# A change to a kernel

A Trainium2 kernel in raw Bass. Each change is traced through the code before it is run; then its result is given, and at the end why.

## The inputs

From the reference program:

~~~python
D_MODEL = 1024
BATCH = 1
SEQ = 512
DEPTH = 2
GRID_W = 64
CTX_LEN = 256
MLA_HEADS = 8
MLA_Q_LORA = 256
MLA_KV_LORA = 128
MLA_NOPE = 64
MLA_ROPE = 32
MLA_V = 64
ROPE_BASE = 10000.0
ATTN_QUERY_BLOCK = 128
FNET_GROUPS = 4
FNET_GROUP_DIM = 128
FNET_WIDTH = FNET_GROUPS * FNET_GROUP_DIM
NAT_HEADS = 8
NAT_HEAD_DIM = 64
NAT_WIDTH = NAT_HEADS * NAT_HEAD_DIM
NAT_WIN_H = 8
NAT_WIN_W = 16
N_BRANCHES = 3
IN_SIZES = (MLA_Q_LORA, MLA_KV_LORA, MLA_ROPE, FNET_WIDTH, NAT_WIDTH, NAT_WIDTH, NAT_WIDTH, N_BRANCHES * D_MODEL)
IN_DIM = sum(IN_SIZES)
N_GROUPS = 4
EXPERTS_PER_GROUP = 8
N_EXPERTS = N_GROUPS * EXPERTS_PER_GROUP
TOP_K = 2
D_EXPERT = 512
MOE_BLOCK = 128
LN_EPS = 1e-6
kernel_name = 'hybrid_mla_fnet_natten_hmoe_dit'
~~~

The reference program's inputs, by name, type and shape:

~~~text
x: float32 [1, 512, 1024]
c: float32 [1, 1024]
ctx: float32 [1, 256, 1024]
c_ctx: float32 [1024]
w_ada: float32 [2, 1024, 6144]
b_ada: float32 [2, 6144]
w_in: float32 [2, 1024, 5536]
b_in: float32 [2, 5536]
q_norm_g: float32 [2, 256]
kv_norm_g: float32 [2, 128]
w_uq: float32 [2, 256, 768]
w_uk: float32 [2, 128, 512]
w_uv: float32 [2, 128, 512]
rpb: float32 [2, 8, 15, 31]
w_o_mla: float32 [2, 512, 1024]
w_o_fnet: float32 [2, 512, 1024]
w_o_nat: float32 [2, 512, 1024]
w_out: float32 [2, 1024, 1024]
b_out: float32 [2, 1024]
ln1_g: float32 [2, 1024]
ln1_b: float32 [2, 1024]
w_rg: float32 [2, 1024, 4]
b_rg: float32 [2, 4]
w_re: float32 [2, 1024, 32]
b_re: float32 [2, 32]
w_gate_e: float32 [2, 32, 1024, 512]
w_up_e: float32 [2, 32, 1024, 512]
w_down_e: float32 [2, 32, 512, 1024]
ln2_g: float32 [2, 1024]
ln2_b: float32 [2, 1024]
~~~

## The kernel

This version passes the check below. Parts that the changes do not touch are left out, as marked.

~~~python
from contextlib import ExitStack
import numpy as np
import concourse.bass as bass
# ... lines 4 to 9 stand in the diff
P = 128
D = 1024
DEPTH = 2
SEQ, CTX = 512, 256
TOK = SEQ + CTX
NTILES = TOK // P
CTX_TILES = CTX // P
KD = D // P
GRID_W = 64
ROWS = SEQ // GRID_W
Q_LORA, KV_LORA, ROPE, NOPE, VDIM, HEADS = 256, 128, 32, 64, 64, 8
QK = NOPE + ROPE
GROUPS, GDIM = 4, 128
WIDTH = 512
WIN_H, WIN_W = 8, 16
IN_DIM = Q_LORA + KV_LORA + ROPE + 4 * WIDTH + 3 * D
COL_F = Q_LORA + KV_LORA + ROPE
COL_NQ, COL_NK, COL_NV = COL_F + WIDTH, COL_F + 2 * WIDTH, COL_F + 3 * WIDTH
COL_G = COL_F + 4 * WIDTH
NE, EG, NG = 32, 8, 4
# ... lines 30 to 35 stand in the diff
ALPHA = float((2 * DEPTH) ** 0.25)
MLA_SCALE = float(QK ** -0.5)
# ... lines 38 to 40 left out
C_ID, C_TRI, C_ONE, C_MASK, C_CSD = 0, 128, 256, 384, 448
# ... lines 42 to 47 left out
def shape_constants():
# ... lines 49 to 53 left out
    col = np.arange(GRID_W)
# ... lines 55 to 71 left out
    for half, pos in enumerate((t // GRID_W, t % GRID_W)):
# ... lines 73 to 85 left out
def program(nc, a, out):
    cst_d, dft_d, tok_d, zero_d = a["cst"], a["dft"], a["tok"], a["zeros"]
    h_d = nc.dram_tensor("h_rows", [TOK, D], F32, kind="Internal").ap()
    y_d = nc.dram_tensor("y_slots", [SLOTS, D], F32, kind="Internal").ap()
    slot_d = [nc.dram_tensor(f"slot_tok{n}", [SLOTS, 1], I32, kind="Internal").ap() for n in range(DEPTH)]
    mod_d = nc.dram_tensor("mod_rows", [96, P], F32, kind="Internal").ap()
    RW = 2 * GRID_W - 1
    rep_d = nc.dram_tensor("rpb_rep", [HEADS * 15, GRID_W * RW], F32, kind="Internal").ap()
    with ExitStack() as ctx:
        def sb(name, shape, dt=F32):
            return ctx.enter_context(nc.sbuf_tensor(name, shape, dt))
# ... lines 97 to 102 stand in the diff
            return A[:, o:o + n]
        def ar3(kb, x, y):
            return ar(kb, x * y).rearrange("p (a b) -> p a b", a=x)
        cst = sb("cst", [P, C_END])
        ident = cst[:, C_ID:C_ID + P]
# ... lines 108 to 111 left out
        rms = sb("rms", [P, NTILES, 2])
        ptmp = sb("ptmp", [P, NTILES])
# ... lines 114 to 121 stand in the diff
        mv2 = sb("mv2", [P, NTILES, 2])
        rstd2 = sb("rstd2", [P, NTILES])
# ... lines 124 to 126 left out
        rinv = sb("rinv", [P, 4])
        gT = sb("gT", [P, 3])
# ... lines 129 to 135 stand in the diff
        hT = ar3(32, KD, TOK)
        ofT = ar3(56, 4, TOK)
# ... lines 138 to 142 left out
        XD = ar3(68, NTILES, 1024)
        ucq = ar3(125, NTILES, 384)
# ... lines 145 to 151 stand in the diff
        ta, tb = ar(6, 512), ar(8, 512)
        PR = [ar(12, TOK), ar(15, TOK)]
# ... lines 154 to 168 left out
        brow = ar(128, 36, 288)
        lg = ar(128, 216, 324).rearrange("p (a b) -> p a b", a=NTILES)
# ... lines 171 to 188 stand in the diff
        groups_done = sem("groups_done")
        vec_taken = sem("vec_taken")
# ... lines 191 to 197 left out
        ada_in, dft_in, mla_in = sem("ada_in"), sem("dft_in"), sem("mla_in")
# ... lines 199 to 204 left out
        z_ready = sem("z_ready")
        sig_ready = sem("sig_ready")
        nmax_ready = sem("nmax_ready")
        probs_ready = sem("probs_ready")
# ... lines 209 to 215 stand in the diff
        hT8_ready = sem("hT8_ready")
        h_out = [sem("h_out0"), sem("h_out1")]
        route_v, route_a = sem("route_v"), sem("route_a")
# ... lines 219 to 234 stand in the diff
        g_in = [sem("g_in0"), sem("g_in1")]
# ... lines 236 to 238 left out
        def barrier(name, eng):
            n = ENG.get(name, 0) + 1
            ENG[name] = n
            eng.drain().then_inc(bars[name], 1)
            for other, s in bars.items():
                if other != name:
                    eng.wait_ge(s, n)
# ... lines 246 to 268 left out
            return base + {"h1": 0, "cq": NTILES, "s8": 2 * NTILES, "s12": 2 * NTILES + 2 * len(qtiles(L))}[stage]
        def ZB(L, stage):
            return (2 * NTILES + 1) * L + 1 + {"h1": 0, "cq": NTILES}[stage]
# ... lines 272 to 276 left out
        vgroups, agroups, sgroups = [], [], []
        chunk_used = []
        wo_used = []
        mark = {}
# ... lines 281 to 284 left out
        def _(pe):
# ... lines 286 to 296 left out
            def close(ins, lst):
                ins.then_inc(groups_done, 1)
                st["g"] += 1
                lst.append(st["g"])
# ... lines 301 to 307 left out
            def slot_for(prev):
                return slot[st["s"] % 2]
# ... lines 310 to 333 stand in the diff
                    for half in range(2):
# ... lines 335 to 565 left out
                pe.wait_ge(vec_taken, len(vgroups))
# ... lines 567 to 570 left out
                pe.wait_ge(vec_taken, len(vgroups))
                ps = vec()
                pe.matmul(ps[0:1, 0:NX], ones[0:NE, 0:1], xe[0:NE, 4:4 + NX], start=True, stop=True)
# ... lines 574 to 636 stand in the diff
                with pe.Fori(0, NX) as j:
                    with pe.If(j < count):
                        pe.wait_ge(X["rows"], j * 16 + 16)
                        for half in range(2):
                            for q in range(4):
                                c = 4 * half + q
                                last = pe.transpose(vbank[half][:, q * P:(q + 1) * P], xb[0][:, c * P:(c + 1) * P],
                                                    ident)
# ... lines 645 to 653 stand in the diff
                        for q in range(4):
                            last = pe.transpose(abank[0][:, q * P:(q + 1) * P], am[0][:, q * P:(q + 1) * P], ident)
                        last.then_inc(X["pe"], 1)
# ... lines 657 to 664 stand in the diff
                barrier("pe", pe)
        @block.vector
        def _(dve):
# ... lines 668 to 672 left out
            def take():
                n = st["v"]
                dve.wait_ge(groups_done, vgroups[n])
                st["v"] += 1
                return vbank[n % 2]
# ... lines 678 to 688 left out
            dve.tensor_tensor(csT[:, :, :], csT[:, :, :], crow[:, :, :], ALU.mult).then_inc(cond_ready, 1)
# ... lines 690 to 710 stand in the diff
                    dve.wait_ge(rstd_ready, RB(L, "h1") + t + 1)
                    if t >= 2:
                        dve.wait_ge(groups_done, mark["z_used", L, t - 2, 1])
                    dve.tensor_scalar(z2[t % 2], x_sb[:, t, :], mv[:, t, 0:1], rstd[:, t:t + 1],
                                      ALU.subtract, ALU.mult).then_inc(z_ready, 1)
                dve.wait_ge(mla_in, 16 * NMLA * (L + 1))
                dve.wait_ge(groups_done, mark["dft_done", L])
# ... lines 718 to 828 left out
                for n, t in enumerate(qt):
                    c = 0 if t >= CTX_TILES else 1
                    T = tt8[n % 2]
# ... lines 832 to 841 left out
                    link(dve.tensor_tensor(T, T, rows["ln_g"], ALU.mult))
                    link(dve.tensor_tensor(x_sb[:, t, :], T, rows["ln_b"], ALU.add))
# ... lines 844 to 917 left out
                        cp.then_inc(route_v, 1)
# ... lines 919 to 956 stand in the diff
                with dve.Fori(0, NX) as j:
# ... lines 958 to 968 stand in the diff
                        dve.tensor_copy(yb[0], slot[1][:, :]).then_inc(X["dve"], 1)
                barrier("dve", dve)
                dve.wait_ge(rows12_in, 64 * (L + 1))
                for n, t in enumerate(qt):
                    c = 0 if t >= CTX_TILES else 1
                    T, Y = t12[n % 2], yg[n % 2]
# ... lines 975 to 983 left out
                    link(dve.tensor_tensor(T, T, rows2["ln_g"], ALU.mult))
                    dve.tensor_tensor(x_sb[:, t, :], T, rows2["ln_b"], ALU.add).then_inc(hT8_ready, 1)
                barrier("dve", dve)
        @block.scalar
        def _(act):
            st = {"a": 0, "i": 0}
            def take():
                n = st["a"]
                act.wait_ge(groups_done, agroups[n])
                st["a"] += 1
                return abank[n % 2]
            act.wait_ge(consts_in, 16 * NCONST)
            act.activation(csT[:, :, :], crow[:, :, :], ACT.Sigmoid).then_inc(sig_ready, 1)
            for L in range(DEPTH):
# ... lines 998 to 1008 left out
                for c, (name, dst, blocks) in enumerate((("f", fT, qb), ("nq", nqT, qb), ("nk", nkT, BLOCKS))):
# ... lines 1010 to 1016 stand in the diff
                        for t in qt:
                            for half in range(2):
                                ps = take()
                                act.copy(XD[:, t, half * 512:(half + 1) * 512], ps[:, :]).then_inc(act_taken, 1)
                        for g in range(GROUPS):
                            for o, nn in qb:
                                ps = take()
                                act.copy(ofT[:, g, o:o + nn], ps[:, 0:nn]).then_inc(act_taken, 1)
# ... lines 1025 to 1032 left out
                def attention(nat):
# ... lines 1034 to 1055 left out
                    dst = oT_nat if nat else oT_mla
# ... lines 1057 to 1066 left out
                for jc in range(2):
                    for b in range(3):
                        for m in range(4):
                            for o, nn in qb:
# ... lines 1071 to 1077 stand in the diff
                                    used.append((vec_taken, gate_vec[GS(L) + n]))
# ... lines 1079 to 1089 left out
                nq = len(qt)
# ... lines 1091 to 1122 stand in the diff
                X = extra[L]
                count = act.value_load(ctl[0:1, NX:NX + 1], min_val=0, max_val=NX)
# ... lines 1125 to 1133 stand in the diff
                barrier("act", act)
        @block.gpsimd
        def _(pool):
# ... lines 1137 to 1149 left out
            for L in range(DEPTH):
# ... lines 1151 to 1182 left out
                for jc in range(2):
                    for b in range(3):
                        for m in range(4):
                            for o, nn in qb:
                                if b > 0:
# ... lines 1188 to 1190 left out
                                    dst = mT[:, 4 * jc + m, o:o + nn]
# ... lines 1192 to 1195 left out
                for n, t in enumerate(qt):
# ... lines 1197 to 1204 left out
                    pool.tensor_tensor(h8[n % 2], h8[n % 2], rows[f"sh{c}"], ALU.add).then_inc(hrow_ready, 1)
                pool.wait_ge(route_v, 2 * L + 2)
                pool.wait_ge(slots_zero, 32)
                for k in range(2):
                    for n, t in enumerate(qt):
                        pool.indirect_dma_start(
                            out=slot_d[L][:, :], out_offset=bass.IndirectOffsetOnAxis(ap=dest[:, k, n:n + 1], axis=0),
                            in_=tokid[:, t:t + 1], in_offset=None).then_inc(scat, 16)
# ... lines 1213 to 1231 stand in the diff
                with pool.Fori(0, NX) as j:
                    with pool.If(j < count):
                        pool.wait_ge(X["ids"], j * 16 + 16)
                        pool.sem_inc(X["go"], 1)
                        pool.indirect_dma_start(
                            out=xb[0], out_offset=None, in_=h_d[:, :],
                            in_offset=bass.IndirectOffsetOnAxis(ap=idx_x[:, 0:1], axis=0)).then_inc(X["rows"], 16)
                barrier("pool", pool)
                for n, t in enumerate(qt):
                    if n >= 2:
                        pool.wait_ge(hT8_ready, before(L) + n - 1)
                    for k in range(2):
                        pool.indirect_dma_start(
                            out=yg[n % 2][k], out_offset=None, in_=y_d[:, :],
                            in_offset=bass.IndirectOffsetOnAxis(ap=dest[:, k, n:n + 1], axis=0)
# ... lines 1247 to 1250 left out
        def _(sp):
# ... lines 1252 to 1262 left out
            w_in, b_in = a["w_in"], a["b_in"]
# ... lines 1264 to 1268 left out
            for L in range(DEPTH):
                if L == 0:
                    for n in range(DEPTH):
                        sp.dma_start(slot_d[n].rearrange("(p c) o -> p (c o)", p=P), zero_d).then_inc(slots_zero, 16)
                    sp.wait_ge(yz_ready, 1)
                    sp.dma_start(y_d[XBASE:SLOTS, :].rearrange("(b p) d -> p b d", p=P),
                                 ar(124, D).unsqueeze(1).to_broadcast([P, NX, D])).then_inc(y_zero, 16)
                    sp.dma_start(x_sb[:, CTX_TILES:NTILES, :], a["x"].rearrange("b (t p) d -> p (b t) d", p=P)
# ... lines 1277 to 1284 stand in the diff
                             ).then_inc(rpb_in, 16)
# ... lines 1286 to 1289 left out
                sp.wait_ge(bias_ready, L + 1)
# ... lines 1291 to 1300 stand in the diff
                load_chunk(w_in[L, :, COL_NK:COL_NK + 512])
                sp.wait_ge(groups_done, mark["dft_done", L])
                broadcast(brq[:, 0:384], b_in[L, 0:384]).then_inc(mla_in, 16)
                broadcast(brq[:, 384:896], b_in[L, COL_NV:COL_NV + 512]).then_inc(mla_in, 16)
# ... lines 1305 to 1321 left out
                with nc.allow_non_contiguous_dma("diagonals of the position bias"):
                    for h in range(HEADS):
                        if h >= 2:
                            sp.wait_ge(nmax_ready, IB[L] + ITEMS[L] + per * (h - 1))
                        for rr in range(2):
                            src = bass.AP(rep_d.tensor, (h * 15 + 1 - rr) * GRID_W * RW + 63,
# ... lines 1328 to 1347 left out
                def mod_row(dst, v, part):
                    src = bass.AP(mod_d.tensor, v * 6 * D + part * D, [[0, P], [1, D]])
# ... lines 1350 to 1361 left out
                for n, t in enumerate(qtiles(L)):
                    sp.wait_ge(hrow_ready, before(L) + n + 1)
                    sp.dma_start(h_d[t * P:(t + 1) * P, :], h8[n % 2]).then_inc(h_out[n % 2], 16)
                for b in range(2):
                    sp.wait_ge(h_out[b], 8 * before(L + 1))
                barrier("sp", sp)
# ... lines 1368 to 1412 stand in the diff
                barrier("sp", sp)
# ... lines 1414 to 1431 left out
~~~

## The check

Each version is built for the chip and then run in the instruction-level simulator with its race detector on. The run must end, and the outputs must be finite and agree with the reference within bounds. A version can fail by a data race, a semaphore race, a deadlock, NaN or inf, wrong values, a read of memory that it has not written, or a refusal by the build. The simulator fills memory that was never written with NaN and refuses most reads of bytes that still belong to an earlier tile.

## Change 1, to the kernel above

~~~diff
--- before.py
+++ after.py
@@ -4,6 +4,7 @@
 from concourse import mybir
 F32 = mybir.dt.float32
 I32 = mybir.dt.int32
+F32R = mybir.dt.float32r
 ALU = mybir.AluOpType
 ACT = mybir.ActivationFunctionType
 AX_X = mybir.AxisListType.X
@@ -30,6 +31,8 @@
 FE = 512
 MAXB = TOK // P
 NX = (2 * TOK) // (P + 1)
+RAW, RING = 6, 4
+UNITS = 6 * NE
 XBASE = NE * P
 SLOTS = XBASE + NX * P
 EPS = 1e-6
@@ -97,6 +100,7 @@
         def sem(name):
             return ctx.enter_context(nc.semaphore(name))
         KB = 256
+        arena_at = (nc.sbuf_base + 31) // 32 * 32
         A = sb("arena", [P, 167 * KB])
         def ar(kb, n, off=0):
             o = int(kb * KB) + off
@@ -114,8 +118,8 @@
         tokid = sb("tokid", [P, NTILES], I32)
         csT = sb("csT", [P, KD, 2])
         crow = sb("crow", [P, KD, 2])
-        modT = sb("modT", [P, 2, 48])
-        bT = sb("bT", [P, 88])
+        modT = sb("modT", [P, 2, 16])
+        bT = sb("bT", [P, 40])
         stat = sb("stat", [P, NTILES, 2, 6])
         mv = sb("mv", [P, NTILES, 2])
         rstd = sb("rstd", [P, NTILES])
@@ -129,7 +133,7 @@
         wtok = sb("wtok", [P, NTILES, 2])
         dest = sb("dest", [P, 2, NTILES], I32)
         ctl = sb("ctl", [P, NX + 1], I32)
-        idb = sb("idb", [P, 2], I32)
+        ids = sb("ids", [P, NE], I32)
         idx_x = sb("idx_x", [P, 1], I32)
         xe = sb("xe", [P, 4 + NX + P])
         W = [ar3(0, KD, 512), ar3(16, KD, 512)]
@@ -145,7 +149,8 @@
         sq = ar(144.5, 384)
         z2 = [ar(157, D), ar(161, D)]
         brq = ar(141, 896)
-        ada_rows, rpb_z, mod_rows = ar(120, P), ar(121, P), ar(122, P)
+        bin_rows, rpb_z, mod_rows = ar(120, P), ar(121, P), ar(122, P)
+        bada, mod_sb = ar(68, 6 * D), ar(92, 6 * D)
         o_mla, o_nat = ar3(125, NTILES, 512), ar3(137, NTILES, 512)
         qT = [ar(0, TOK), ar(3, TOK)]
         kT = [ar(149, TOK), ar(152, TOK)]
@@ -171,18 +176,25 @@
         rt = ar(128, 480, 540).rearrange("p (a b) -> p a b", a=NTILES)
         oh = ar(128, 384, 1020).rearrange("p (k a b) -> p k a b", k=2, a=NTILES)
         em = ar(128, 192, 1404).rearrange("p (a b) -> p a b", a=NTILES)
-        wg = [ar3(0, KD, FE), ar3(16, KD, FE)]
-        wu = [ar3(32, KD, FE), ar3(48, KD, FE)]
-        wd = [ar3(64, 4, D), ar3(80, 4, D)]
-        xb = [ar(96, D), ar(100, D)]
-        xbT = [ar3(104, KD, P), ar3(108, KD, P)]
-        sgm = [ar(112, FE), ar(114, FE)]
-        am = [ar(116, FE), ar(118, FE)]
-        aT = [ar3(120, 4, P), ar3(122, 4, P)]
-        yb = [ar(124, D), ar(128, D)]
-        rows2 = {n: ar(132 + 4 * k, D) for k, n in enumerate(["ln_g", "ln_b", "gf0", "gf1"])}
-        yg = [[ar(148, D), ar(152, D)], [ar(156, D), ar(160, D)]]
-        t12 = [ar(96, D), ar(100, D)]
+        def rd3(kb, x, y):
+            t = nc.alloc_sbuf_tensor_at(f"round{kb}", [P, x * y], F32R, offset=arena_at + 1024 * kb)
+            return t[:, :].rearrange("p (a b) -> p a b", a=x)
+        raw = [ar3(8 * r, 4, 512) for r in range(RAW)]
+        whi = [rd3(48 + 16 * r, 4, 512) for r in range(RING)]
+        wlo = [rd3(56 + 16 * r, 4, 512) for r in range(RING)]
+        xb = [ar(112, D), ar(116, D)]
+        xTh = [rd3(120, KD, P), rd3(124, KD, P)]
+        xTl = [rd3(128, KD, P), rd3(132, KD, P)]
+        aTh = [rd3(136, 4, P), rd3(138, 4, P)]
+        aTl = [rd3(140, 4, P), rd3(142, 4, P)]
+        sgm = ar(144, FE)
+        am = [ar(146, FE), ar(148, FE)]
+        yb = [ar(150, D), ar(154, D)]
+        wg, wu, wd = ar3(0, KD, FE), ar3(16, KD, FE), ar3(32, 4, D)
+        xbT, aT = ar3(48, KD, P), ar3(52, 4, P)
+        rows2 = {n: ar(56 + 4 * k, D) for k, n in enumerate(["ln_g", "ln_b", "gf0", "gf1"])}
+        yg = [[ar(72, D), ar(76, D)], [ar(80, D), ar(84, D)]]
+        t12 = [ar(88, D), ar(92, D)]
         slot = [ctx.enter_context(nc.psum_tensor(f"slot{n}", [P, 1024], F32)) for n in range(2)]
         vbank = [ctx.enter_context(nc.psum_tensor(f"vbank{n}", [P, 512], F32)) for n in range(2)]
         abank = [ctx.enter_context(nc.psum_tensor(f"abank{n}", [P, 512], F32)) for n in range(2)]
@@ -209,7 +221,7 @@
         perm_ready = sem("perm_ready")
         bias_in = [sem("bias_in0"), sem("bias_in1")]
         bias_ready = sem("bias_ready")
-        mod_out = sem("mod_out")
+        mod_out, mod_back = sem("mod_out"), sem("mod_back")
         pool_sum = sem("pool_sum")
         t_ready = sem("t_ready")
         hrow_ready = sem("hrow_ready")
@@ -219,16 +231,17 @@
         scat = sem("scatter_done")
         slots_zero = sem("slots_zero")
         bars = {e: sem(f"phase_{e}") for e in ("pe", "dve", "act", "pool", "sp")}
-        ids_in = [sem("ids_in0"), sem("ids_in1")]
+        ids_in = sem("ids_in")
         rows_got = [sem("rows_got0"), sem("rows_got1")]
-        wgu_in = [sem("wgu_in0"), sem("wgu_in1")]
-        wd_in = [sem("wd_in0"), sem("wd_in1")]
-        xt_done, gu_done, at_done, dn_done = sem("xt_done"), sem("gu_done"), sem("at_done"), sem("dn_done")
-        xT_ready, sgm_ready, am_ready, aT_ready = sem("xT_ready"), sem("sgm_ready"), sem("am_ready"), sem("aT_ready")
-        amid = sem("am_half")
+        raw_in = [sem(f"raw_in{r}") for r in range(RAW)]
+        hi_ready, lo_ready = sem("hi_ready"), sem("lo_ready")
+        unit_used = sem("unit_used")
+        xt_done, at_done = sem("xt_done"), sem("at_done")
+        xh_ready, xl_ready = sem("xh_ready"), sem("xl_ready")
+        ah_ready, al_ready = sem("ah_ready"), sem("al_ready")
+        sgm_ready, am_ready, amid = sem("sgm_ready"), sem("am_ready"), sem("am_half")
         y_ready = sem("y_ready")
         yz_ready, y_zero = sem("yz_ready"), sem("y_zero")
-        gather_go = sem("gather_go")
         y_stored = [sem("y_stored0"), sem("y_stored1")]
         extra = [{k: sem(f"x{n}_{k}") for k in ("ids", "rows", "w", "pe", "dve", "act", "y", "end", "go")} for n in range(DEPTH)]
         amid2 = [sem("x0_mid"), sem("x1_mid")]
@@ -310,24 +323,21 @@
             pe.wait_ge(consts_in, 16 * NCONST)
             for L in range(DEPTH):
                 qt, qb = qtiles(L), qblocks(L)
-                pe.wait_ge(ada_in, 32 * (L + 1))
+                pe.wait_ge(ada_in, 48 * (L + 1))
                 ps = vec()
-                last = pe.transpose(ps[:, 0:88], ada_rows[0:88, :], ident[0:88, 0:88])
+                last = pe.transpose(ps[:, 0:40], bin_rows[0:40, :], ident[0:40, 0:40])
                 close(last, vgroups)
                 pe.wait_ge(cond_ready, 1)
                 for j in range(12):
                     w = chunk()
                     ps = vec()
-                    for m in range(4):
-                        for k in range(KD):
-                            last = pe.matmul(ps[:, 2 * m:2 * m + 2], w[:, k, m * P:(m + 1) * P], csT[:, k, :],
-                                             start=(k == 0), stop=(k == KD - 1))
+                    for k in range(KD):
+                        last = pe.matmul(ps[0:2, :], csT[:, k, :], w[:, k, :], start=(k == 0), stop=(k == KD - 1))
                     close(last, vgroups)
                     chunk_end()
-                pe.wait_ge(z_ready, ZB(L, "h1"))
+                pe.wait_ge(mod_back, 32 * (L + 1))
                 ps = vec()
-                close(pe.transpose(ps[0:96, 0:P], modT[:, :, :].rearrange("p v j -> p (v j)"), ident), vgroups)
-                mark["mod", L] = len(vgroups)
+                close(pe.transpose(ps[:, 0:32], mod_rows[0:32, :], ident[0:32, 0:32]), vgroups)
                 barrier("pe", pe)
                 for n, t in enumerate(range(NTILES)):
                     pe.wait_ge(z_ready, ZB(L, "h1") + n + 1)
@@ -574,63 +584,68 @@
                 close(pe.matmul(ps[0:1, NX:NX + 1], xe[0:NE, 0:1], ones[0:NE, 0:1], start=True, stop=True),
                       vgroups)
                 barrier("pe", pe)
-                EB = NE * L
-                def XT(b, i, k):
-                    pe.wait_ge(rows_got[b], (k + (NE // 2 * L + 1)) * 16)
+                EB, UB = NE * L, UNITS * L
+                def XT(b, i):
+                    pe.wait_ge(rows_got[b], 16 * (NE // 2 * L) + 16 if isinstance(i, int) and i < 2
+                               else (i - b) * 8 + 16 * (NE // 2 * L + 1))
                     for half in range(2):
                         if not (isinstance(i, int) and 2 * EB + 2 * i + half - 1 <= 0):
-                            pe.wait_ge(xT_ready, i * 2 + (2 * EB + half - 1))
+                            pe.wait_ge(xl_ready, i * 2 + (2 * EB + half - 1))
                         for q in range(4):
                             c = 4 * half + q
                             last = pe.transpose(vbank[half][:, q * P:(q + 1) * P], xb[b][:, c * P:(c + 1) * P], ident)
                         last.then_inc(xt_done, 1)
-                def GU(b, i, k):
-                    pe.wait_ge(xT_ready, i * 2 + (2 * EB + 2))
-                    pe.wait_ge(wgu_in[b], (k + (NE // 2 * L + 1)) * 32)
+                def unit(n0, it, parts, out_ap, first, final):
+                    pe.wait_ge(lo_ready, it * 12 + (n0 + UB + 1))
+                    for k, (ph, pl) in enumerate(parts):
+                        for m, (st_, w) in enumerate(((ph, whi[n0 % RING]), (ph, wlo[n0 % RING]),
+                                                      (pl, whi[n0 % RING]))):
+                            last = pe.matmul(out_ap, st_, w[:, k, :], start=(first and k == 0 and m == 0),
+                                             stop=(final and k == 3 and m == 2))
+                    last.then_inc(unit_used, 1)
+                def gate_or_up(n0, it, b, which):
+                    for kh in range(2):
+                        parts = [(xTh[b][:, 4 * kh + k, :], xTl[b][:, 4 * kh + k, :]) for k in range(4)]
+                        unit(n0 + kh, it, parts, slot[0][:, which * FE:(which + 1) * FE], kh == 0, kh == 1)
+                def GU_wait(b, i):
+                    pe.wait_ge(xl_ready, i * 2 + (2 * EB + 2))
                     if not (isinstance(i, int) and EB + i <= 0):
                         pe.wait_ge(am_ready, i + EB)
-                    for ww, o in ((wg[b], 0), (wu[b], FE)):
-                        for c in range(KD):
-                            last = pe.matmul(slot[0][:, o:o + FE], xbT[b][:, c, :], ww[:, c, :],
-                                             start=(c == 0), stop=(c == KD - 1))
-                    last.then_inc(gu_done, 1)
                 def AT(b, i):
                     pe.wait_ge(am_ready, i + (EB + 1))
                     if not (isinstance(i, int) and EB + i <= 0):
-                        pe.wait_ge(aT_ready, i + EB)
+                        pe.wait_ge(al_ready, i + EB)
                     for q in range(4):
                         last = pe.transpose(abank[0][:, q * P:(q + 1) * P], am[b][:, q * P:(q + 1) * P], ident)
                     last.then_inc(at_done, 1)
-                def DN(b, i, k):
-                    pe.wait_ge(aT_ready, i + (EB + 1))
-                    pe.wait_ge(wd_in[b], (k + (NE // 2 * L + 1)) * 16)
+                def DN(n0, it, b, i):
+                    pe.wait_ge(al_ready, i + (EB + 1))
                     if not (isinstance(i, int) and EB + i <= 0):
                         pe.wait_ge(y_ready, i + EB)
-                    for half in range(2):
-                        for q in range(4):
-                            last = pe.matmul(slot[1][:, half * 512:(half + 1) * 512], aT[b][:, q, :],
-                                             wd[b][:, q, half * 512:(half + 1) * 512], start=(q == 0), stop=(q == 3))
-                    last.then_inc(dn_done, 1)
-                XT(0, 0, 0)
-                GU(0, 0, 0)
-                XT(1, 1, 0)
-                def pair(it):
-                    GU(1, it * 2 + 1, it)
-                    XT(0, it * 2 + 2, it + 1)
-                    AT(0, it * 2)
-                    DN(0, it * 2, it)
-                    GU(0, it * 2 + 2, it + 1)
-                    XT(1, it * 2 + 3, it + 1)
-                    AT(1, it * 2 + 1)
-                    DN(1, it * 2 + 1, it)
-                pair(0)
+                    parts = [(aTh[b][:, k, :], aTl[b][:, k, :]) for k in range(4)]
+                    for ch in range(2):
+                        unit(n0 + ch, it, parts, slot[1][:, ch * 512:(ch + 1) * 512], True, True)
+                def step(n0, it, i, b, turn):
+                    GU_wait(b, i)
+                    gate_or_up(n0, it, b, 0)
+                    AT(1 - b, i - 1)
+                    gate_or_up(n0 + 2, it, b, 1)
+                    if turn:
+                        XT(1 - b, i + 1)
+                    DN(n0 + 4, it, 1 - b, i - 1)
+                XT(0, 0)
+                GU_wait(0, 0)
+                gate_or_up(0, 0, 0, 0)
+                gate_or_up(2, 0, 0, 1)
+                XT(1, 1)
+                step(4, 0, 1, 1, True)
+                step(10, 0, 2, 0, True)
                 with pe.Fori(1, NE // 2 - 1) as it:
-                    pair(it)
-                GU(1, NE - 1, NE // 2 - 1)
-                AT(0, NE - 2)
-                DN(0, NE - 2, NE // 2 - 1)
+                    step(4, it, it * 2 + 1, 1, True)
+                    step(10, it, it * 2 + 2, 0, True)
+                step(UNITS - 8, 0, NE - 1, 1, False)
                 AT(1, NE - 1)
-                DN(1, NE - 1, NE // 2 - 1)
+                DN(UNITS - 2, 0, 1, NE - 1)
                 barrier("pe", pe)
                 X = extra[L]
                 count = pe.value_load(ctl[0:1, NX:NX + 1], min_val=0, max_val=NX)
@@ -645,9 +660,9 @@
                         last.then_inc(X["pe"], 1)
                         pe.wait_ge(X["dve"], j * 3 + 1)
                         pe.wait_ge(X["w"], j * 48 + 48)
-                        for ww, o in ((wg[0], 0), (wu[0], FE)):
+                        for ww, o in ((wg, 0), (wu, FE)):
                             for c in range(KD):
-                                last = pe.matmul(slot[0][:, o:o + FE], xbT[0][:, c, :], ww[:, c, :],
+                                last = pe.matmul(slot[0][:, o:o + FE], xbT[:, c, :], ww[:, c, :],
                                                  start=(c == 0), stop=(c == KD - 1))
                         last.then_inc(X["pe"], 1)
                         pe.wait_ge(X["dve"], j * 3 + 2)
@@ -657,8 +672,8 @@
                         pe.wait_ge(X["act"], j * 2 + 2)
                         for half in range(2):
                             for q in range(4):
-                                last = pe.matmul(slot[1][:, half * 512:(half + 1) * 512], aT[0][:, q, :],
-                                                 wd[0][:, q, half * 512:(half + 1) * 512],
+                                last = pe.matmul(slot[1][:, half * 512:(half + 1) * 512], aT[:, q, :],
+                                                 wd[:, q, half * 512:(half + 1) * 512],
                                                  start=(q == 0), stop=(q == 3))
                         last.then_inc(X["pe"], 1)
                 barrier("pe", pe)
@@ -690,21 +705,21 @@
             for L in range(DEPTH):
                 qt, qb = qtiles(L), qblocks(L)
                 ps = take()
-                dve.tensor_copy(bT[:, :], ps[:, 0:88]).then_inc(vec_taken, 1)
-                dve.wait_ge(vec_taken, st["v"])
+                dve.tensor_copy(bT[:, :], ps[:, 0:40]).then_inc(vec_taken, 1)
+                dve.wait_ge(ada_in, 48 * (L + 1))
                 for j in range(12):
                     ps = take()
-                    dve.tensor_tensor(
-                        modT[:, :, 4 * j:4 * j + 4], ps[:, 0:8].rearrange("p (m v) -> p v m", v=2),
-                        bT[:, 4 * j:4 * j + 4].unsqueeze(1).to_broadcast([P, 2, 4]), ALU.add).then_inc(vec_taken, 1)
+                    cols = slice(j * 512, (j + 1) * 512)
+                    dve.tensor_tensor(mod_sb[0:2, cols], ps[0:2, :], bada[0:2, cols], ALU.add).then_inc(vec_taken, 1)
                 dve.wait_ge(vec_taken, st["v"])
-                dve.tensor_scalar(modT[:, :, 8:16], modT[:, :, 8:16], 1.0, None, ALU.add)
-                dve.tensor_scalar(modT[:, :, 32:40], modT[:, :, 32:40], 1.0, None, ALU.add).then_inc(z_ready, 1)
-                ps = take()
-                dve.tensor_copy(mod_rows[0:96, :], ps[0:96, 0:P]).then_inc(vec_taken, 1)
+                dve.tensor_scalar(mod_sb[0:2, D:2 * D], mod_sb[0:2, D:2 * D], 1.0, None, ALU.add)
+                dve.tensor_scalar(mod_sb[0:2, 4 * D:5 * D], mod_sb[0:2, 4 * D:5 * D], 1.0, None, ALU.add
+                                  ).then_inc(z_ready, 1)
                 dve.wait_ge(rpb_in, 16 * (L + 1))
                 dve.tensor_scalar(rpb_z[0:HEADS * 15, 48:79], rpb_z[0:HEADS * 15, 48:79], 1.0 / NAT_SCALE, None,
                                   ALU.mult).then_inc(bias_ready, 1)
+                ps = take()
+                dve.tensor_copy(modT[:, :, :].rearrange("p v j -> p (v j)"), ps[:, 0:32]).then_inc(vec_taken, 1)
                 barrier("dve", dve)
                 for t in range(NTILES):
                     moments(x_sb[:, t, :], t, mv).then_inc(stats_ready, 1)
@@ -919,38 +934,52 @@
                 ps = take()
                 dve.tensor_copy(ctl[0:1, 0:NX + 1], ps[0:1, 0:NX + 1]).then_inc(vec_taken, 1)
                 barrier("dve", dve)
-                EB = NE * L
-                def XTc(b, i):
+                EB, UB = NE * L, UNITS * L
+                def lower(n0, it):
+                    dve.wait_ge(hi_ready, it * 12 + (n0 + UB + 1))
+                    dve.tensor_tensor(wlo[n0 % RING][:, :, :], raw[n0 % RAW][:, :, :],
+                                      whi[n0 % RING][:, :, :].bitcast(F32), ALU.subtract).then_inc(lo_ready, 1)
+                def XTl(b, i):
                     for half in range(2):
-                        dve.wait_ge(xt_done, i * 2 + (2 * EB + half + 1))
-                        dve.tensor_copy(xbT[b][:, 4 * half:4 * half + 4, :].rearrange("p a b -> p (a b)"),
-                                        vbank[half][:, :]).then_inc(xT_ready, 1)
-                def SW(b, i):
+                        dve.wait_ge(xh_ready, i * 2 + (2 * EB + half + 1))
+                        dst = xTl[b][:, 4 * half:4 * half + 4, :].rearrange("p a b -> p (a b)")
+                        up = xTh[b][:, 4 * half:4 * half + 4, :].rearrange("p a b -> p (a b)")
+                        dve.tensor_tensor(dst, vbank[half][:, :], up.bitcast(F32), ALU.subtract
+                                          ).then_inc(xl_ready, 1)
+                def ATl(b, i):
+                    dve.wait_ge(ah_ready, i + (EB + 1))
+                    dve.tensor_tensor(aTl[b][:, :, :].rearrange("p a b -> p (a b)"), abank[0][:, :],
+                                      aTh[b][:, :, :].rearrange("p a b -> p (a b)").bitcast(F32), ALU.subtract
+                                      ).then_inc(al_ready, 1)
+                def SW(n_up, it, b, i):
                     dve.wait_ge(sgm_ready, i + (EB + 1))
-                    dve.tensor_tensor(am[b], slot[0][:, 0:FE], sgm[b], ALU.mult).then_inc(amid, 1)
+                    dve.tensor_tensor(am[b], slot[0][:, 0:FE], sgm, ALU.mult).then_inc(amid, 1)
                     dve.wait_ge(amid, i + (EB + 1))
+                    dve.wait_ge(unit_used, it * 12 + (n_up + UB + 1))
                     dve.tensor_tensor(am[b], slot[0][:, FE:2 * FE], am[b], ALU.mult).then_inc(am_ready, 1)
-                def YC(b, i, k):
-                    dve.wait_ge(dn_done, i + (EB + 1))
-                    if not (isinstance(k, int) and NE // 2 * L + k <= 0):
-                        dve.wait_ge(y_stored[b], k * 16 + 8 * NE * L)
-                    dve.tensor_copy(yb[b], slot[1][:, :]).then_inc(y_ready, 1)
-                XTc(0, 0)
-                SW(0, 0)
-                XTc(1, 1)
-                def pair(it):
-                    SW(1, it * 2 + 1)
-                    XTc(0, it * 2 + 2)
-                    YC(0, it * 2, it)
-                    SW(0, it * 2 + 2)
-                    XTc(1, it * 2 + 3)
-                    YC(1, it * 2 + 1, it)
-                pair(0)
+                def step(n0, it, i, b, turn):
+                    lower(n0 + 4, it)
+                    lower(n0 + 5, it)
+                    ATl(1 - b, i - 1)
+                    lower(n0 + 6, it)
+                    lower(n0 + 7, it)
+                    SW(n0 + 3, it, b, i)
+                    if turn:
+                        XTl(1 - b, i + 1)
+                        lower(n0 + 8, it)
+                        lower(n0 + 9, it)
+                XTl(0, 0)
+                for n in range(8):
+                    lower(n, 0)
+                SW(3, 0, 0, 0)
+                XTl(1, 1)
+                step(4, 0, 1, 1, True)
+                step(10, 0, 2, 0, True)
                 with dve.Fori(1, NE // 2 - 1) as it:
-                    pair(it)
-                SW(1, NE - 1)
-                YC(0, NE - 2, NE // 2 - 1)
-                YC(1, NE - 1, NE // 2 - 1)
+                    step(4, it, it * 2 + 1, 1, True)
+                    step(10, it, it * 2 + 2, 0, True)
+                step(UNITS - 8, 0, NE - 1, 1, False)
+                ATl(1, NE - 1)
                 barrier("dve", dve)
                 X = extra[L]
                 count = dve.value_load(ctl[0:1, NX:NX + 1], min_val=0, max_val=NX)
@@ -958,11 +987,11 @@
                     with dve.If(j < count):
                         dve.wait_ge(X["pe"], j * 4 + 1)
                         for half in range(2):
-                            last = dve.tensor_copy(xbT[0][:, 4 * half:4 * half + 4, :].rearrange("p a b -> p (a b)"),
+                            last = dve.tensor_copy(xbT[:, 4 * half:4 * half + 4, :].rearrange("p a b -> p (a b)"),
                                                    vbank[half][:, :])
                         last.then_inc(X["dve"], 1)
                         dve.wait_ge(X["act"], j * 2 + 1)
-                        dve.tensor_tensor(am[1], slot[0][:, 0:FE], sgm[0], ALU.mult).then_inc(amid2[L], 1)
+                        dve.tensor_tensor(am[1], slot[0][:, 0:FE], sgm, ALU.mult).then_inc(amid2[L], 1)
                         dve.wait_ge(amid2[L], j + 1)
                         dve.tensor_tensor(am[0], slot[0][:, FE:2 * FE], am[1], ALU.mult).then_inc(X["dve"], 1)
                         dve.wait_ge(X["pe"], j * 4 + 4)
@@ -1010,7 +1039,7 @@
                     for m in range(4):
                         for o, nn in blocks:
                             ps = take()
-                            col = 48 + 4 * c + m
+                            col = 4 * c + m
                             act.activation(dst[:, m, o:o + nn], ps[:, 0:nn], ACT.Identity,
                                            bias=bT[:, col:col + 1], scale=1.0).then_inc(act_taken, 1)
                     if name == "f":
@@ -1071,7 +1100,7 @@
                                 ps = take()
                                 if n >= 2:
                                     act.wait_ge(*used[n - 2])
-                                col = 64 + 8 * b + 4 * jc + m
+                                col = 16 + 8 * b + 4 * jc + m
                                 act.activation(sg[n % 2][:, 0:nn], ps[:, 0:nn], ACT.Sigmoid, bias=bT[:, col:col + 1],
                                                scale=1.0).then_inc(act_taken, 1)
                                 if b == 0:
@@ -1091,32 +1120,57 @@
                 act.activation(lg[:, 0:nq, 0:NG], lg[:, 0:nq, 0:NG], ACT.Exp)
                 act.activation(rt[:, 0:nq, 12:13], rt[:, 0:nq, 12:13], ACT.Exp).then_inc(route_a, 1)
                 barrier("act", act)
-                EB = NE * L
-                def SG(b, i):
-                    act.wait_ge(gu_done, i + (EB + 1))
-                    act.activation(sgm[b], slot[0][:, 0:FE], ACT.Sigmoid).then_inc(sgm_ready, 1)
-                def ATc(b, i):
+                EB, UB = NE * L, UNITS * L
+                def upper(n0, it):
+                    act.wait_ge(raw_in[n0 % RAW], it * 32 + 16 * (n0 // RAW + UNITS // RAW * L + 1))
+                    if not (isinstance(it, int) and n0 + 12 * it < RING):
+                        act.wait_ge(unit_used, it * 12 + (n0 + UB + 1 - RING))
+                    act.copy(whi[n0 % RING][:, :, :], raw[n0 % RAW][:, :, :]).then_inc(hi_ready, 1)
+                def XTh(b, i):
+                    for half in range(2):
+                        act.wait_ge(xt_done, i * 2 + (2 * EB + half + 1))
+                        act.copy(xTh[b][:, 4 * half:4 * half + 4, :].rearrange("p a b -> p (a b)"),
+                                 vbank[half][:, :]).then_inc(xh_ready, 1)
+                def ATh(b, i):
                     act.wait_ge(at_done, i + (EB + 1))
-                    act.copy(aT[b].rearrange("p a b -> p (a b)"), abank[0][:, :]).then_inc(aT_ready, 1)
-                def ST(b, i):
+                    act.copy(aTh[b][:, :, :].rearrange("p a b -> p (a b)"), abank[0][:, :]).then_inc(ah_ready, 1)
+                def SG(n_gate, it):
+                    act.wait_ge(unit_used, it * 12 + (n_gate + UB + 1))
+                    act.activation(sgm, slot[0][:, 0:FE], ACT.Sigmoid).then_inc(sgm_ready, 1)
+                def Y(n_down, it, b, i, k):
+                    act.wait_ge(unit_used, it * 12 + (n_down + UB + 1))
+                    if not (isinstance(k, int) and NE // 2 * L + k <= 0):
+                        act.wait_ge(y_stored[b], k * 16 + 8 * NE * L)
+                    act.copy(yb[b], slot[1][:, :]).then_inc(y_ready, 1)
                     act.wait_ge(y_ready, i + (EB + 1))
                     act.dma_start(y_d[bass.ds(i * P, P), :], yb[b]).then_inc(y_stored[b], 16)
-                SG(0, 0)
-                def pair(it):
-                    SG(1, it * 2 + 1)
-                    ATc(0, it * 2)
-                    ST(0, it * 2)
-                    SG(0, it * 2 + 2)
-                    ATc(1, it * 2 + 1)
-                    ST(1, it * 2 + 1)
-                pair(0)
+                def step(n0, it, i, b, k, turn):
+                    upper(n0 + 4, it)
+                    upper(n0 + 5, it)
+                    ATh(1 - b, i - 1)
+                    SG(n0 + 1, it)
+                    upper(n0 + 6, it)
+                    upper(n0 + 7, it)
+                    if turn:
+                        XTh(1 - b, i + 1)
+                        upper(n0 + 8, it)
+                        upper(n0 + 9, it)
+                    Y(n0 + 5, it, 1 - b, i - 1, k)
+                XTh(0, 0)
+                for n in range(6):
+                    upper(n, 0)
+                SG(1, 0)
+                upper(6, 0)
+                upper(7, 0)
+                XTh(1, 1)
+                step(4, 0, 1, 1, 0, True)
+                step(10, 0, 2, 0, 0, True)
                 with act.Fori(1, NE // 2 - 1) as it:
-                    pair(it)
-                SG(1, NE - 1)
-                ATc(0, NE - 2)
-                ST(0, NE - 2)
-                ATc(1, NE - 1)
-                ST(1, NE - 1)
+                    step(4, it, it * 2 + 1, 1, it, True)
+                    step(10, it, it * 2 + 2, 0, it, True)
+                step(UNITS - 8, 0, NE - 1, 1, NE // 2 - 1, False)
+                ATh(1, NE - 1)
+                Y(UNITS - 1, 0, 1, NE - 1, NE // 2 - 1)
                 for b in range(2):
                     act.wait_ge(y_stored[b], 8 * NE * (L + 1))
                 barrier("act", act)
@@ -1125,9 +1179,9 @@
                 with act.Fori(0, NX) as j:
                     with act.If(j < count):
                         act.wait_ge(X["pe"], j * 4 + 2)
-                        act.activation(sgm[0], slot[0][:, 0:FE], ACT.Sigmoid).then_inc(X["act"], 1)
+                        act.activation(sgm, slot[0][:, 0:FE], ACT.Sigmoid).then_inc(X["act"], 1)
                         act.wait_ge(X["pe"], j * 4 + 3)
-                        act.copy(aT[0].rearrange("p a b -> p (a b)"), abank[0][:, :]).then_inc(X["act"], 1)
+                        act.copy(aT.rearrange("p a b -> p (a b)"), abank[0][:, :]).then_inc(X["act"], 1)
                         act.wait_ge(X["dve"], j * 3 + 3)
                         act.dma_start(y_d[bass.ds(j * P + XBASE, P), :], yb[0]).then_inc(X["y"], 16)
                 barrier("act", act)
@@ -1213,19 +1267,14 @@
                 pool.wait_ge(scat, 32 * (before(L) + nq))
                 barrier("pool", pool)
                 EB = NE * L
-                def gather(b, i, k):
-                    pool.wait_ge(ids_in[b], (k + (NE // 2 * L + 1)) * 16)
-                    if not (isinstance(i, int) and i < 2):
-                        pool.wait_ge(xt_done, i * 2 + (2 * EB - 2))
-                    pool.sem_inc(gather_go, 1)
+                pool.wait_ge(ids_in, 16 * (L + 1))
+                for i in range(NE):
+                    if i >= 2:
+                        pool.wait_ge(xt_done, 2 * (EB + i - 1))
                     pool.indirect_dma_start(
-                        out=xb[b], out_offset=None, in_=h_d[:, :],
-                        in_offset=bass.IndirectOffsetOnAxis(ap=idb[:, b:b + 1], axis=0)).then_inc(rows_got[b], 16)
-                gather(0, 0, 0)
-                gather(1, 1, 0)
-                with pool.Fori(1, NE // 2) as it:
-                    gather(0, it * 2, it)
-                    gather(1, it * 2 + 1, it)
+                        out=xb[i % 2], out_offset=None, in_=h_d[:, :],
+                        in_offset=bass.IndirectOffsetOnAxis(ap=ids[:, i:i + 1], axis=0)
+                    ).then_inc(rows_got[i % 2], 16)
                 barrier("pool", pool)
                 X = extra[L]
                 count = pool.value_load(ctl[0:1, NX:NX + 1], min_val=0, max_val=NX)
@@ -1277,8 +1326,9 @@
                                  ).then_inc(consts_in, 16)
                     sp.dma_start(x_sb[:, 0:CTX_TILES, :], a["ctx"].rearrange("b (t p) d -> p (b t) d", p=P)
                                  ).then_inc(consts_in, 16)
-                sp.dma_start(ada_rows[0:48, :], a["b_ada"][L].rearrange("(j p) -> j p", p=P)).then_inc(ada_in, 16)
-                sp.dma_start(ada_rows[48:88, :], b_in[L, COL_F:IN_DIM].rearrange("(j p) -> j p", p=P)
+                for v_ in range(2):
+                    sp.dma_start(bada[v_:v_ + 1, :], a["b_ada"][L].rearrange("(o n) -> o n", o=1)).then_inc(ada_in, 16)
+                sp.dma_start(bin_rows[0:40, :], b_in[L, COL_F:IN_DIM].rearrange("(j p) -> j p", p=P)
                              ).then_inc(ada_in, 16)
                 sp.wait_ge(rpb_zero, L + 1)
                 sp.dma_start(rpb_z[0:HEADS * 15, 48:79], a["rpb"][L].rearrange("h r c -> (h r) c")
@@ -1291,10 +1341,12 @@
                 sp.dma_start(rep_d.rearrange("r (c w) -> r c w", w=RW),
                              rpb_z[0:HEADS * 15, 0:RW].unsqueeze(1).to_broadcast([HEADS * 15, GRID_W, RW])
                              ).then_inc(rep_out, 16)
-                sp.wait_ge(vec_taken, mark["mod", L])
-                sp.dma_start(mod_d, mod_rows[0:96, :]).then_inc(mod_out, 16)
+                sp.wait_ge(z_ready, ZB(L, "h1"))
+                sp.dma_start(mod_d.rearrange("(v j) p -> v (j p)", v=2), mod_sb[0:2, :]).then_inc(mod_out, 16)
+                sp.wait_ge(mod_out, 16 * (L + 1))
+                for v_ in range(2):
+                    sp.dma_start(mod_rows[16 * v_:16 * v_ + 16, :], mod_d[48 * v_:48 * v_ + 16, :]).then_inc(mod_back, 16)
                 sp.wait_ge(rep_out, 16 * (L + 1))
-                sp.wait_ge(mod_out, 16 * (L + 1))
                 sp.wait_ge(y_zero, 16)
                 barrier("sp", sp)
                 sp.dma_start(dft, dft_d).then_inc(dft_in, 16)
@@ -1368,45 +1420,49 @@
                 wgf = a["w_gate_e"].rearrange("l e d f -> (l e d) f")
                 wuf = a["w_up_e"].rearrange("l e d f -> (l e d) f")
                 wdf = a["w_down_e"].rearrange("l e f d -> (l e f) d")
-                def weights(sems, b, e, inc_wd):
-                    s_gu, s_d = sems
-                    at = (e + L * NE)
-                    sp.dma_start(wg[b], wgf[bass.ds(at * D, D), :].rearrange("(k p) f -> p k f", p=P)
-                                 ).then_inc(s_gu, 16)
-                    sp.dma_start(wu[b], wuf[bass.ds(at * D, D), :].rearrange("(k p) f -> p k f", p=P)
-                                 ).then_inc(s_gu, 16)
-                    inc_wd()
-                    sp.dma_start(wd[b], wdf[bass.ds(at * FE, FE), :].rearrange("(k p) f -> p k f", p=P)
-                                 ).then_inc(s_d, 16)
-                EB = NE * L
-                def load(b, i, k):
-                    first = isinstance(i, int) and i < 2
-                    if not first:
-                        sp.wait_ge(rows_got[b], (k + NE // 2 * L) * 16)
-                    sp.dma_start(idb[:, b:b + 1], slot_d[L][bass.ds(i * P, P), :]).then_inc(ids_in[b], 16)
-                    if not first:
-                        sp.wait_ge(gu_done, i + (EB - 1))
-                    def down_free():
-                        if not first:
-                            sp.wait_ge(dn_done, i + (EB - 1))
-                    weights((wgu_in[b], wd_in[b]), b, i, down_free)
-                load(0, 0, 0)
-                load(1, 1, 0)
+                sp.dma_start(ids[:, :], slot_d[L][0:XBASE, :].rearrange("(e p) o -> p (e o)", p=P), allow_slow_non_contiguous=True
+                             ).then_inc(ids_in, 16)
+                def load_unit(n0, it):
+                    if not (isinstance(it, int) and n0 + 12 * it < RAW):
+                        sp.wait_ge(lo_ready, it * 12 + (n0 + UNITS * L + 1 - RAW))
+                    if n0 < 4:
+                        i, c = 0, n0
+                    elif n0 >= UNITS - 2:
+                        i, c = NE, n0 - UNITS + 6
+                    else:
+                        i, c = it * 2 + (1 + (n0 - 4) // 6), (n0 - 4) % 6
+                    dst = raw[n0 % RAW]
+                    if c < 4:
+                        w = wgf if c < 2 else wuf
+                        src = w[bass.ds(i * D + (L * NE * D + (c % 2) * 512), 512), :]
+                    else:
+                        src = wdf[bass.ds(i * FE + (L * NE - 1) * FE, FE), (c - 4) * 512:(c - 3) * 512]
+                    sp.dma_start(dst, src.rearrange("(k p) f -> p k f", p=P)).then_inc(raw_in[n0 % RAW], 16)
+                for n in range(16):
+                    load_unit(n, 0)
+                with sp.Fori(1, NE // 2 - 1) as it:
+                    for n in range(4, 16):
+                        load_unit(n, it)
+                for n in range(UNITS - 8, UNITS):
+                    load_unit(n, 0)
+                barrier("sp", sp)
+                X = extra[L]
                 broadcast(rows2["ln_g"], a["ln2_g"][L]).then_inc(rows12_in, 16)
                 broadcast(rows2["ln_b"], a["ln2_b"][L]).then_inc(rows12_in, 16)
                 for v_ in range(2):
                     mod_row(rows2[f"gf{v_}"], v_, 5).then_inc(rows12_in, 16)
-                with sp.Fori(1, NE // 2) as it:
-                    load(0, it * 2, it)
-                    load(1, it * 2 + 1, it)
-                barrier("sp", sp)
-                X = extra[L]
                 count = sp.value_load(ctl[0:1, NX:NX + 1], min_val=0, max_val=NX)
                 with sp.Fori(0, NX) as j:
                     with sp.If(j < count):
                         e = sp.value_load(ctl[0:1, bass.ds(j, 1)], min_val=0, max_val=NE - 1)
                         sp.dma_start(idx_x[:, 0:1], slot_d[L][bass.ds(j * P + XBASE, P), :]).then_inc(X["ids"], 16)
-                        weights((X["w"], X["w"]), 0, e, lambda: None)
+                        at = e + L * NE
+                        sp.dma_start(wg, wgf[bass.ds(at * D, D), :].rearrange("(k p) f -> p k f", p=P)
+                                     ).then_inc(X["w"], 16)
+                        sp.dma_start(wu, wuf[bass.ds(at * D, D), :].rearrange("(k p) f -> p k f", p=P)
+                                     ).then_inc(X["w"], 16)
+                        sp.dma_start(wd, wdf[bass.ds(at * FE, FE), :].rearrange("(k p) f -> p k f", p=P)
+                                     ).then_inc(X["w"], 16)
                         sp.wait_ge(X["y"], j * 16 + 16)
                         sp.sem_inc(X["end"], 1)
                 barrier("sp", sp)
~~~

### Trace

1. The diff in order.
- Constants: `F32R`, `RAW, RING = 6, 4`, `UNITS = 192`.
- `arena_at` is taken before the arena is allocated.
- `modT` shrinks to 16 columns per vector, `bT` to 40, and `idb` becomes `ids [P, 32]`.
- `bada` (68–92 KB) and `mod_sb` (92–116) are new; `mod_rows` is now DMA-filled.
- The MoE arena is relaid: raw units 0–48, hi/lo rings 48–112, `xb` 112–120, split activations 120–144, `sgm`, `am`, `yb` up to 158.
- The semaphores are replaced.
- PE: the modulation matmul gives rows, and MoE runs in units of three float32r products.
- DVE makes the low parts; ACT makes the high parts and stores.
- Pool gathers statically; SP streams units and loads `rows2` after a barrier.

2. Modulation values. `ps[0:2, :]` is `csT[:, k, :]` against `w[:, k, :]`: M=2, N=512, one bank. Chunk j lands in `mod_sb[0:2, 512j:512j+512]`. Row v of `mod_d` viewed `(v j) p -> v (j p)` then has the old layout, 48 rows of 128 per vector. The +1 covers D:2D (j 8–15) and 4D:5D (j 32–39), as before. `mod_rows` takes rows 0–15 and 48–63, and the transpose gives `modT[p, 16v + j]`. Left-out readers of `modT` are not printed; the two parts kept are the first shift and scale.

3. Modulation order. `bada` comes from two DMAs and `bin_rows` from a third, all on `ada_in`; PE and DVE both wait 48(L+1), the full sum. Could SP and DVE block each other? DVE raises `z_ready`, then does the rpb scaling and raises `bias_ready`, and only then takes the transpose. SP passes `bias_ready`, then waits `z_ready`, stores, waits `mod_out`, and loads with `mod_back`. PE waits 32(L+1) there. DVE's take comes after everything SP needs, so no cycle exists. The `mod_d` store is waited on before its reread, as the Trainium skill's DMA page demands of dependent DMAs. `mod_sb` is drained before the SP barrier.

4. Bias columns. `b_in[COL_F:]` is 5120 = 40×128. The old offset 48 becomes 0 and 64 becomes 16, matching both ACT edits. ACT's `bT` read is past a barrier, and the DVE read of `bT` that the removed wait guarded is gone.

5. Unit numbering. Units 0–3 are expert 0's gate and up. For n0=4, it=0: i=1, c=0. For n0=8: c=4, rows `1*FE + (L*32-1)*FE`, which is expert 0's down. n0=10 gives i=2. In a middle trip, it=7, n0=15: unit 99, i=16, c=5, so the down of expert 15, as `DN(n0+4, it, 1-b, i-1)` in step(10) uses. At the end, 184 gives i=31, c=0; 190 gives i=32, c=4, so expert 31. The loop 1..14 covers units 16–183. Since 12 divides by 6 and by 4, slot indices depend on n0 alone.

6. Raw ring. Load n waits `lo_ready >= n-5`, meaning `lower(n-6)` is complete. That in turn waited `hi_ready` of n-6, so both readers are done. Unit 6 overwrites raw[0] after lower 0. `raw_in` for n=19, it=14 (unit 187): 14*32+16*(3+1)=512 = 16*(187//6+1), correct. One load per slot is outstanding.

7. Hi/lo ring. `upper(n)` waits `unit_used >= n-3`, so unit n-4 has been consumed; `lower(n)` follows through `hi_ready`. PE waits `lo_ready >= n+1` before reading either. The skips for n<4 and n<6 in L=1 lie behind barriers.

8. Does the prologue deadlock? PE needs low parts 0–3 only. ACT's `upper(4)`, `upper(5)` need units 0 and 1; `SG(1,0)` needs 2 used; `upper(6)`, `upper(7)` need units 2 and 3. DVE's lowers 4–7 follow ACT, then `SW` needs `sgm_ready`. `XT(1,1)` needs `xl_ready` 1 and 2, already reached. Then `GU_wait(1,1)` needs 4 and `am_ready` 1, both supplied by DVE. No cycle.

9. Steady step, n0=4, i=1. PE runs 4, 5, AT(0), 6, 7, XT(2), 8, 9. ACT runs upper 8, 9 (units 4, 5), ATh, SG(5), upper 10, 11 (units 6, 7), XTh, upper 12, 13 (units 8, 9), Y(9). DVE runs lower 8, 9, ATl(0), lower 10, 11, SW(7), XTl, lower 12, 13. Unit 8 needs `al_ready` 1 and `lo_ready` 9, both ahead of upper 12. Y needs unit 9 only. The last step 184 ends at upper 191 and Y(191), so no unit is skipped or doubled.

10. PSUM. Gate fills bank 0 of `slot[0]`, up bank 1. SG reads bank 0 after unit n0+1 while PE writes bank 1; a different bank is safe by the Trainium skill's PSUM page, and each `start` clears only its own bank. DVE's second `SW` read waits for n0+3. The next gate write waits `am_ready`. `vbank[half]` is read by ACT, then DVE through `xh_ready`, and rewritten only at `xl_ready >= 2i+half-1`. `abank[0]` is ordered by `ah_ready` and `al_ready`, `slot[1]` by `y_ready`.

11. Single `sgm`: is it overwritten early? SG(i) waits for gate units that PE ran after `am_ready >= i`, so SW(i-1) has read it. `am[b]`: DVE's `ATl(i-1)` precedes `SW(i)`, and it follows AT(i-1), hence AT(i-2). `aTh[b]`: ACT passed Y(i-2) before ATh(i-1), so DN(i-3) is done. `xTh` for i+1 comes after SG saw expert i's units. All closed.

12. Gathers. Row i waits `xt_done >= 2(EB+i-1)`, exactly XT(i-2). PE's `rows_got` at i=2, b=0: 16+16=32; i=31, b=1: 240+16=256. `y_stored` at k=15 waits 240 in L=0, fifteen prior stores. `ids` is loaded after the scatter barrier and guarded by `ids_in`.

13. Legality. High parts are written by ACT as float32r and low parts by DVE as float32r; the bitcast reads the same bytes. Each DVE op has at most one PSUM tensor. Three products lose only lo·lo, so precision stays near fp32. The `round` names are distinct and span 48–144, inside the arena if `nc.sbuf_base` is its start; that builder behaviour is not printed.

14. Later phases. SP keeps its barrier count: one after streaming, two after the extras. `rows2` at 56–72 is loaded after the first, clear of `wg`, `wu`, `wd`, `xbT`, `aT` (0–54) and of `xb` upward. `yg` and `t12` (72–96) are used after the next barrier.

15. Forecast. No printed wait or index fails. The riskiest access is the aliased hi/lo ring, closed by `act.wait_ge(unit_used, it * 12 + (n0 + UB + 1 - RING))`. Remaining doubt rests on the fixed-address float32r tensors and unseen `modT` readers. A pass is expected.

Verdict before the run: it passes the check (chance of passing: 79 in 100).

### Result

The version passed the check.

## Why change 1 passed

A near version was refused by the build:

~~~text
ValueError: Your last dimension for slot_tok0 ap.ap=[[1, 128], [128, 32]] isn't contiguous! This results in O(n) DMAs for 1 element each. Fix or silence with `dma_start(..., allow_slow_non_contiguous=True)` or `with nc.allow_non_contiguous_dma(reason=...)`, which add [1, 1] padding
  line 1485, in kernel: program(nc, aps, out)
  line 1299, in program: @block.sync
  line 1423, in _: sp.dma_start(ids[:, :], slot_d[L][0:XBASE, :].rearrange("(e p) o -> p (e o)", p=P)
~~~

From that version to this one:

~~~diff
--- before.py
+++ after.py
@@ -103,5 +103,4 @@
         arena_at = (nc.sbuf_base + 31) // 32 * 32
         A = sb("arena", [P, 167 * KB])
-        AR = nc.alloc_sbuf_tensor_at("arena_round", [P, 167 * KB], F32R, offset=arena_at)
         def ar(kb, n, off=0):
             o = int(kb * KB) + off
@@ -179,5 +178,6 @@
         em = ar(128, 192, 1404).rearrange("p (a b) -> p a b", a=NTILES)
         def rd3(kb, x, y):
-            return AR[:, int(kb * KB):int(kb * KB) + x * y].rearrange("p (a b) -> p a b", a=x)
+            t = nc.alloc_sbuf_tensor_at(f"round{kb}", [P, x * y], F32R, offset=arena_at + 1024 * kb)
+            return t[:, :].rearrange("p (a b) -> p a b", a=x)
         raw = [ar3(8 * r, 4, 512) for r in range(RAW)]
         whi = [rd3(48 + 16 * r, 4, 512) for r in range(RING)]
@@ -1421,5 +1421,5 @@
                 wuf = a["w_up_e"].rearrange("l e d f -> (l e d) f")
                 wdf = a["w_down_e"].rearrange("l e f d -> (l e f) d")
-                sp.dma_start(ids[:, :], slot_d[L][0:XBASE, :].rearrange("(e p) o -> p (e o)", p=P)
+                sp.dma_start(ids[:, :], slot_d[L][0:XBASE, :].rearrange("(e p) o -> p (e o)", p=P), allow_slow_non_contiguous=True
                              ).then_inc(ids_in, 16)
                 def load_unit(n0, it):
~~~

The easiest place to break was the new id load. It replaces one `slot_d[L][bass.ds(i * P, P), :]` load per expert with a single DMA over `slot_d[L][0:XBASE, :].rearrange("(e p) o -> p (e o)", p=P)`. That source is [[1, 128], [128, 32]]: partition p reads 32 ids that lie 128 elements apart, so its last dimension is not contiguous.

The builder refuses such a DMA unless the call or a context allows it; the rule comes from the message. The near version's error names `slot_tok0` with exactly this pattern and points at this `sp.dma_start(ids[:, :], ...`. The passing version adds `allow_slow_non_contiguous=True` to that call.

The addresses were right either way: `ids[p, e]` receives slot `e*128 + p`, which `ids[:, i:i + 1]` then gathers by. The Trainium skill's DMA page says a strided last dimension lowers to one descriptor per element. Here that is 128 × 32 = 4096, or 256 per engine plus a completion descriptor if 16 engines share it, far below 65,535. The flag therefore accepts slowness and changes no address.

Order is kept by `pool.wait_ge(ids_in, 16 * (L + 1))` before the gathers. The weight stream is kept by the `unit_used` wait in `upper` and the `lo_ready` wait in `load_unit`. A chip run: not run.

The trace in hindsight. The forecast was right, but the trace never met the refusal that the near version shows: step 12 checks only when `ids` is loaded, and step 13's legality check leaves that DMA's stride out. Steps 6, 7, 10 and 11, on ring and PSUM reuse, carried the pass.

Step 9 is false in "The last step 184 ends at upper 191 and Y(191)": that call makes `Y(n0 + 5, ...)`, which is Y(189); Y(191) is the separate epilogue call after `ATh(1, NE - 1)`. Its conclusion that no unit is skipped stands.

Step 13 rested on unprinted builder behaviour of `nc.sbuf_base`, and steps 2 and 15 on unseen `modT` readers. The pass settles both doubts for the build and the simulator.

To carry over. When a change merges per-item loads into one rearranged DMA, write out the access pattern and check that its last step is 1, or that the call or a context allows a non-contiguous one, besides checking its semaphore.
